# A change to a kernel

A Trainium2 kernel in raw Bass. Each change is traced through the code before it is run; then its result is given, and at the end why.

## The inputs

From the reference program:

~~~python
D_MODEL = 1024
BATCH = 1
SEQ = 256
DEPTH = 2
DEC_BATCH = 1
DEC_SEQ = 32
PAST_LEN = 512
CHUNK = 64
MIX_WIDTH = D_MODEL
C_CONV = MIX_WIDTH // 2
CONV_WIDTH = 31
N_HEADS = 8
HEAD_DIM = (MIX_WIDTH - C_CONV) // N_HEADS
ATT_WIDTH = N_HEADS * HEAD_DIM
N_IDX_HEADS = 8
IDX_DIM = 64
MAX_TOPK = 256
Q_BLOCK = 128
D_FF = 2816
ROPE_THETA = 10000.0
EPS = 1e-6
ATT_SCALE = HEAD_DIM ** -0.5
IDX_SCALE = IDX_DIM ** -0.5
IDX_HEAD_SCALE = N_IDX_HEADS ** -0.5
IN_COLS = 2 * C_CONV + 3 * ATT_WIDTH + N_IDX_HEADS * IDX_DIM + IDX_DIM + N_IDX_HEADS
kernel_name = 'hymba_conformer_dsa_stream_step'
_drawn_inputs = setup_inputs
def setup_inputs(seed: int = 0) -> dict:
    key = jax.random.key(seed)
    ks = jax.random.split(key, 24)
    f32 = jnp.float32
    def nrm(k, shape, scale):
        return jax.random.normal(k, shape, f32) * scale
    def gain(k, shape):
        return 1.0 + 0.02 * jax.random.normal(k, shape, f32)
    return {
        'x_prompt': nrm(ks[0], (BATCH, SEQ, D_MODEL), 1.0),
        'x_sample': nrm(ks[1], (DEC_BATCH, DEC_SEQ, D_MODEL), 1.0),
        'cache_k': nrm(ks[2], (DEPTH, DEC_BATCH, PAST_LEN, N_HEADS, HEAD_DIM), 1.0),
        'cache_v': nrm(ks[3], (DEPTH, DEC_BATCH, PAST_LEN, N_HEADS, HEAD_DIM), 1.0),
        'cache_kidx': nrm(ks[4], (DEPTH, DEC_BATCH, PAST_LEN, IDX_DIM), 1.0),
        'state_conv': nrm(ks[5], (DEPTH, DEC_BATCH, CONV_WIDTH - 1, C_CONV), 0.5),
        'ffn1_norm_pre': gain(ks[6], (DEPTH, D_MODEL)),
        'ffn1_norm_post': gain(ks[7], (DEPTH, D_MODEL)),
        'ffn1_w_up': nrm(ks[8], (DEPTH, D_MODEL, 2 * D_FF), D_MODEL ** -0.5),
        'ffn1_w_down': nrm(ks[9], (DEPTH, D_FF, D_MODEL), D_FF ** -0.5),
        'mix_norm_pre': gain(ks[10], (DEPTH, D_MODEL)),
        'mix_norm_post': gain(ks[11], (DEPTH, D_MODEL)),
        'w_in': nrm(ks[12], (DEPTH, D_MODEL, IN_COLS), D_MODEL ** -0.5),
        'conv_w': nrm(ks[13], (DEPTH, CONV_WIDTH, C_CONV), CONV_WIDTH ** -0.5),
        'conv_b': nrm(ks[14], (DEPTH, C_CONV), 0.02),
        'conv_ln_g': gain(ks[15], (DEPTH, C_CONV)),
        'conv_ln_b': nrm(ks[16], (DEPTH, C_CONV), 0.02),
        'w_out': nrm(ks[17], (DEPTH, MIX_WIDTH, D_MODEL), MIX_WIDTH ** -0.5),
        'ffn2_norm_pre': gain(ks[18], (DEPTH, D_MODEL)),
        'ffn2_norm_post': gain(ks[19], (DEPTH, D_MODEL)),
        'ffn2_w_up': nrm(ks[20], (DEPTH, D_MODEL, 2 * D_FF), D_MODEL ** -0.5),
        'ffn2_w_down': nrm(ks[21], (DEPTH, D_FF, D_MODEL), D_FF ** -0.5),
    }
def setup_inputs(seed=0):
    import zlib
    import numpy as np
    out = dict(_drawn_inputs(seed))
    spreads = {}
    factors = {'ffn2_norm_pre': 3.009, 'ffn2_norm_post': 3.907}
    for name, (base, spread) in spreads.items():
        noise = np.random.default_rng([zlib.crc32(name.encode()), seed]).standard_normal(out[name].shape)
        drawn = base * np.exp(spread * noise) if base else spread * noise
        out[name] = __import__('jax').numpy.asarray(drawn.astype(out[name].dtype))
    for name, factor in factors.items():
        out[name] = (out[name] * factor).astype(out[name].dtype)
    return out
~~~

## The kernel

This version passes the check below. Parts that the changes do not touch are left out, as marked.

~~~python
from contextlib import ExitStack
import numpy as np
import concourse.bass as bass
from concourse import mybir
F32 = mybir.dt.float32
F32R = mybir.dt.float32r
ALU = mybir.AluOpType
ACT = mybir.ActivationFunctionType
P = 128
D = 1024
SEQ = 256
DEC = 32
T = SEQ + DEC
PAST = 512
SKEYS = PAST + DEC
DEPTH = 2
DFF = 2816
KD = D // P
KF = DFF // P
CC = 512
CT = CC // P
TAPS = 31
HIST = TAPS - 1
HEADS = 8
HD = 64
CHUNK = 64
THETA = 10000.0
TOPK_P = min(256, SEQ // 4)
TOPK_S = min(256, SKEYS // 4)
EPS = 1e-6
STRIP = 256
NEG = -1.0e30
BARRED = -1.0e38
TAKEN = -3.0e38
# ... lines 35 to 40 stand in the diff
EXT = HIST + SEQ + HIST + DEC
CO = EXT - HIST
SAMPLE_AT = SEQ + HIST
U_UP, U_DOWN, U_IN, U_OUT = 4 * UP_STEPS, 24, 24, 8
U_LAYER = 2 * (U_UP + U_DOWN) + U_IN + U_OUT
QUAD = P // 4
TQ = (TAPS + 3) // 4
GROUPS = CC // QUAD
SPAN = CO + 4 * (TQ - 1)
SPAN0 = (0, P, T - P)
KEEP_BUSY = 6
MERGED = 5
# ... lines 53 to 55 left out
QI, A, G, Q, K, V = 0, 4, 8, 12, 16, 20
def ffn_unit(f):
    return (f // 2) * U_LAYER + (f % 2) * (U_UP + U_DOWN + U_IN + U_OUT)
def mix_unit(m):
    return m * U_LAYER + U_UP + U_DOWN
def gain(n, l, c):
    return (n * DEPTH + l) * KD + c
def cvec(n, l, ct):
    return 6 * DEPTH * KD + (n * DEPTH + l) * CT + ct
def build(nc, ins, consts, outs):
    (y_prompt, y_sample, prompt_k, prompt_v, prompt_ki, prompt_conv,
     sample_k, sample_v, sample_ki, sample_conv) = outs
    with ExitStack() as ctx:
# ... lines 69 to 71 left out
        at = [0]
        def sb(name, shape, dt=F32):
            size = int(np.prod(shape[1:])) * 4
            t = nc.alloc_sbuf_tensor_at(name, list(shape), dt, offset=BASE + at[0])
            at[0] += (size + 31) // 32 * 32
            assert at[0] <= SIZE - 64, (name, at[0])
            return t
        def sem(name):
            return ctx.enter_context(nc.semaphore(name))
        raw = sb("raw", [P, 2, 8, STRIP])
        whi = sb("whi", [P, 4, 8, P], F32R)
        wlo = sb("wlo", [P, 4, 8, P], F32R)
        x = sb("x", [P, KD, T])
        hh = sb("hh", [P, KD, T], F32R)
        hl = sb("hl", [P, KD, T], F32R)
# ... lines 87 to 103 left out
        proj_at = at[0]
        proj = sb("proj", [P, 24 * T])
        ident = sb("ident", [P, P])
        ones = sb("ones", [P, P])
# ... lines 108 to 110 left out
        par = sb("par", [P, 120])
        tap4 = sb("tap4", [P, DEPTH * GROUPS * TQ])
# ... lines 113 to 129 left out
        at[0] = g_at
# ... lines 131 to 139 left out
        at[0] = kc_at
# ... lines 141 to 146 left out
        at[0] = g_at
        sqx = sb("sqx", [P, KD, T])
        at[0] = rel_at
        prob = sb("prob", [P, 2, SKEYS])
        at[0] = ropa_at
        probP = sb("probP", [P, 4, 384])
        assert at[0] <= kc_at
        at[0] = g_at
        pairT = sb("pairT", [P, 4, 384])
        assert at[0] <= rel_at
        at[0] = proj_at
        krow = sb("krow", [P, 3, CC])
        crow = sb("crow", [HIST, 2, CC])
        assert at[0] <= proj_at + Q * T * 4
        at[0] = proj_at + QI * T * 4
        rep.append(sb("rep1", [P, 4, 2, SPAN]))
        assert at[0] <= proj_at + Q * T * 4
        at[0] = proj_at + Q * T * 4
        kidx = sb("kidx", [P, 4, 2 * HD])
        wtail = sb("wtail", [P, KD, WIDX])
# ... lines 167 to 172 stand in the diff
        assert at[0] <= proj_at + 24 * T * 4
        at[0] = shared_a
        probT = sb("probT", [P, 2, 640])
# ... lines 176 to 183 stand in the diff
        def bank(b, rows=slice(0, P), lo=0, n=T):
            return ps[rows, 512 * b + lo:512 * b + lo + n]
        const_in = sem("const_in")
        ident_in = sem("ident_in")
# ... lines 188 to 193 stand in the diff
        x_T = sem("x_T")
        loaded = [sem("loaded0"), sem("loaded1")]
        hi_ready = sem("hi_ready")
        lo_ready = sem("lo_ready")
        w_used = sem("w_used")
        x_ready = sem("x_ready")
        sq_ready = sem("sq_ready")
# ... lines 201 to 205 left out
        hh_ready = sem("hh_ready")
        hl_ready = sem("hl_ready")
# ... lines 208 to 241 left out
        lg_done = sem("lg_done")
        rel_ready = sem("rel_ready")
        rel_used = sem("rel_used")
        glu_r = sem("glu_r")
        sig_ready = sem("sig_ready")
        u_ready = sem("u_ready")
        st_T = sem("st_T")
# ... lines 249 to 255 stand in the diff
        yc_saved = sem("yc_saved")
        mu_done = sem("mu_done")
        dev_ready = sem("dev_ready")
        csq_ready = sem("csq_ready")
        csq_used = sem("csq_used")
        croot_ready = sem("croot_ready")
        cn_ready = sem("cn_ready")
# ... lines 263 to 286 left out
        ms_ready = sem("ms_ready")
        w_of = {0: ("ffn1_w_up", "ffn1_w_down"), 1: ("ffn2_w_up", "ffn2_w_down")}
        def strip_view(w, l, r0, rows, c0):
            return ins[w][l, r0:r0 + rows, :].rearrange("(k p) n -> p k n", p=P)[:, :, bass.ds(c0, STRIP)]
        block = ctx.enter_context(nc.Block())
        @block.sync
        def _(sp):
            def load(q, wait, src, n=8):
                sp.wait_ge(lo_ready, wait)
                sp.dma_start(raw[:, q, 0:n, :], src).then_inc(loaded[q], 16)
# ... lines 297 to 301 left out
            def down_step(f, i):
                w = w_of[f % 2][1]
                u = ffn_unit(f) + U_UP
                for r in range(6):
                    d, part = divmod(r, 3)
                    load(r % 2, u + 12 * i + 2 * r - 2,
                         strip_view(w, f // 2, part * 8 * P, PARTS[part] * P, (2 * i + d) * STRIP), PARTS[part])
            def in_step(m, i, c0):
                u = mix_unit(m)
                load(0, u + 4 * i - 2, strip_view("w_in", m, 0, D, c0))
                load(1, u + 4 * i, strip_view("w_in", m, 0, D, c0 + STRIP))
            def replicate(b):
                for j in range(4):
# ... lines 315 to 327 stand in the diff
                    m = f // 2
                    up_step(f, 1)
                    sp.wait_ge(crow_ready, 2 * m + 2)
                    sp.wait_ge(krow_ready, 3 * m + 3)
                    sp.dma_start(prompt_conv[m, 0], crow[:, 0, :]).then_inc(late_out, 16)
                    sp.dma_start(sample_conv[m, 0], crow[:, 1, :]).then_inc(late_out, 16)
                    sp.dma_start(prompt_k[m, 0].rearrange("(j p) h d -> p j (h d)", p=P), krow[:, 0:2, :]).then_inc(late_out, 16)
                    sp.dma_start(sample_k[m, 0].rearrange("p h d -> p (h d)"), krow[0:DEC, 2, :]).then_inc(late_out, 16)
                with sp.Fori(2 if f % 2 else 1, UP_STEPS) as i:
                    up_step(f, i)
                if f % 2 == 0:
                    m = f // 2
                    kix = ins["cache_kidx"][m, 0].rearrange("(j p) d -> p j d", p=P)
                    w_tail = ins["w_in"][m].rearrange("(k p) n -> p k n", p=P)[:, :, KI_COL:KI_COL + WIDX]
                    sp.wait_ge(lo_ready, ffn_unit(f) + U_UP - 2)
                    sp.dma_start(wtail[:], w_tail).then_inc(tail_in, 16)
                    sp.dma_start(kidx[:, :, 0:HD], kix).then_inc(kidx_in, 16)
                    sp.dma_start(kidx[:, :, HD:2 * HD], kix).then_inc(kidx_in, 16)
                    sp.dma_start(statein[:], ins["state_conv"][m, 0]).then_inc(state_in, 16)
                with sp.Fori(0, 2) as i:
                    down_step(f, i)
                if f % 2 == 0:
                    in_step(m, 0, QI_COL)
                    in_step(m, 1, 0)
                    sp.wait_ge(x_ready, 8 * (3 * m + 1) + 1)
                    sp.dma_start(kc[:], ins["cache_k"][m, 0].rearrange("(j p) h d -> p j (h d)", p=P)).then_inc(kc_in, 16)
                    sp.dma_start(vc[:], ins["cache_v"][m, 0].rearrange("(j p) h d -> p j (h d)", p=P)).then_inc(vc_in, 16)
                    with sp.Fori(2, 5) as i:
                        in_step(m, i, (i - 1) * 2 * STRIP)
                    sp.wait_ge(u_ready, 4 * m + 4)
                    sp.wait_ge(st_ready, m + 1)
                    sp.wait_ge(kcT_done, 4 * m + 4)
# ... lines 360 to 366 left out
                    sp.wait_ge(vrow_ready, 3 * m + 3)
                    sp.wait_ge(kirow_ready, m + 1)
                    sp.dma_start(prompt_v[m, 0].rearrange("(j p) h d -> p j (h d)", p=P), vrow[:, 0:2, :]).then_inc(rows_out, 16)
                    sp.dma_start(sample_v[m, 0].rearrange("p h d -> p (h d)"), vrow[0:DEC, 2, :]).then_inc(rows_out, 16)
                    sp.dma_start(prompt_ki[m, 0].rearrange("(j p) d -> p j d", p=P), kirow[:, 0:2, :]).then_inc(rows_out, 16)
                    sp.dma_start(sample_ki[m, 0], kirow[0:DEC, 2, :]).then_inc(rows_out, 16)
            for half in range(2):
                cols = slice(half * 512, (half + 1) * 512)
                for tt, (t0, n) in enumerate(TOK):
                    sp.wait_ge(yrow_ready, 3 * half + tt + 1)
                    dst = y_prompt[0, t0:t0 + n, cols] if tt < 2 else y_sample[0, :, cols]
                    sp.dma_start(dst, xrow[0:n, tt, cols]).then_inc(y_out, 16)
            sp.wait_ge(y_out, 16 * 6)
            sp.wait_ge(rows_out, 16 * 4 * DEPTH)
            sp.wait_ge(late_out, 16 * 4 * DEPTH)
        @block.scalar
        def _(act):
# ... lines 384 to 388 left out
            def split_hi(unit, raw_slot, split_slot, half, raw_count, n=8, old=True):
                act.wait_ge(loaded[raw_slot], 16 * raw_count)
                if old:
                    act.wait_ge(w_used, unit - 3)
                act.activation(whi[:, split_slot, 0:n, :], raw[:, raw_slot, 0:n, half * P:(half + 1) * P],
                               ACT.Copy).then_inc(hi_ready, 1)
            def split_quad(u0, i, rel, down_raw=None, old=True):
                q, half = divmod(rel, 2)
                split_hi(u0 + 4 * i + rel, q, rel, half, u0 // 4 + i + 1, 8, old)
            def split_x(s, hq, g, between=None):
                for c in range(KD):
                    if between is not None:
                        between(c)
                    act.wait_ge(x_ready, 8 * s + c + 1)
                    act.activation(hh[:, c, :], x[:, c, :], ACT.Copy, scale=par[:, g + c:g + c + 1]).then_inc(hh_ready, 1)
                    act.activation(sqx[:, c, :], x[:, c, :], ACT.Square).then_inc(sq_ready, 1)
            def pre_root(s):
                act.wait_ge(sx_done, s + 1)
                act.activation(root[:], bank(6), ACT.Sqrt, bias=epsc[:, 0:1], scale=1.0 / D).then_inc(root_ready, 1)
            def post_root(s, half_step):
                k = 4.0 if half_step else 1.0
                act.wait_ge(ss_done, s + 1)
                act.activation(rcol[:], ps[:].rearrange("p (b n) -> p b n", b=8)[:, 5:8, 0], ACT.Sqrt,
                               bias=epsc[:, 1:2] if half_step else epsc[:, 0:1], scale=k / D).then_inc(root_ready, 1)
            def save_y(s, c, b, slot, unit):
                act.wait_ge(w_used, unit + 1)
                act.wait_ge(acc_ready, 9 * s + c + 1)
                act.activation(ysq[:, slot * T:(slot + 1) * T], bank(b), ACT.Square).then_inc(ysq_ready, 1)
                act.activation(y[:, bass.ds(c * T, T)], bank(b), ACT.Copy).then_inc(y_saved, 1)
            def sqrt_table():
                link(act.activation(stat[:, 80:81], epsc[:, 0:1], ACT.Sqrt))
            def ffn(f, s):
                u = ffn_unit(f)
                def up_step(i, first):
                    if first:
                        split_quad(u + 4, i, 0)
                        split_quad(u + 4, i, 1)
                        pre_root(s)
                    for j in range(2):
# ... lines 428 to 430 left out
                        if not first:
                            split_quad(u + 4, i, j)
                    for j in range(2):
                        split_quad(u + 4, i, 2 + j)
                        act.wait_ge(gt_ready, KF * f + 2 * i + j + 1)
                        act.activation(ghi[:, bass.ds((2 * i + j) * T, T)], gt[:, j * T:(j + 1) * T],
                                       ACT.Copy).then_inc(ghi_ready, 1)
# ... lines 438 to 443 stand in the diff
                    jj = j + 4
                    if jj < 12:
                        r, half = divmod(jj, 2)
                        split_hi(ud + 12 * i + jj, r % 2, jj % 4, half, ud // 4 + 3 * i + r // 2 + 1, PARTS[r % 3])
                    elif not last:
                        r, half = divmod(jj - 12, 2)
                        split_hi(ud + 12 * i + jj, r % 2, jj % 4, half, ud // 4 + 3 * i + 3 + r // 2 + 1, 8)
# ... lines 451 to 457 left out
                if f % 2 == 0:
                    act.wait_ge(tail_in, 16 * (f // 2 + 1))
                    act.activation(wthi[:], wtail[:], ACT.Copy).then_inc(tail_hi, 1)
                down_step(1, f == 2 * DEPTH - 1)
                post_root(s, True)
            def save_rows(m, c):
                if c in (1, 2):
                    tt = c - 1
                    act.wait_ge(krow_T, 3 * m + tt + 1)
                    act.activation(krow[:, tt, :], bank(tt, n=CC), ACT.Copy).then_inc(krow_ready, 1)
                if c == 3:
                    act.wait_ge(krow_T, 3 * m + 3)
                    act.activation(krow[0:DEC, 2, :], bank(2, slice(64, 64 + DEC), n=CC), ACT.Copy).then_inc(krow_ready, 1)
                if c in (4, 5):
                    g = c - 4
                    act.wait_ge(crow_T, 2 * m + g + 1)
                    act.activation(crow[:, g, :], bank(2, slice(32 * g, 32 * g + HIST), n=CC), ACT.Copy).then_inc(crow_ready, 1)
            def save_cached(m, c):
# ... lines 476 to 478 left out
                act.activation(kiTs[:, 0:PAST], bank(7, n=PAST), ACT.Copy).then_inc(kiTs_ready, 1)
            def mixer(m, s):
                u = mix_unit(m)
                def save_proj(k, n):
                    act.wait_ge(w_used, u + k + 1)
                    act.activation(proj[:, k * T:(k + 1) * T], bank(PROJ_BANK[k // 4] + k % 4),
                                   ACT.Copy).then_inc(proj_saved, 1)
# ... lines 486 to 490 left out
                act.activation(wiT[HD:WIDX, :], bank(4, slice(HD, WIDX)), ACT.Copy).then_inc(tail_saved, 1)
# ... lines 492 to 497 left out
                act.activation(kiTs[:, PAST:SKEYS], kiT[:, SEQ:T], ACT.Copy).then_inc(kiTs_ready, 1)
                save_proj(A, 0)
                split_next(A)
                for g in range(2):
                    act.wait_ge(lgS_done, 2 * m + g + 1)
                    act.activation(relS[:, g, :], bank(4 + 2 * g, n=SKEYS), ACT.Relu,
                                   scale=(HD * HEADS) ** -0.5).then_inc(relS_ready, 1)
                for h in range(HEADS):
                    b = INDEX_BANKS[h % 4]
                    act.wait_ge(lg_done, 8 * m + h + 1)
                    act.activation(bank(b, n=384), bank(b, n=384), ACT.Relu,
                                   scale=(HD * HEADS) ** -0.5).then_inc(rel_ready, 1)
# ... lines 510 to 571 left out
                def save_att(hp):
                    act.wait_ge(pv_done, 10 * m + (3, 6, 8, 10)[hp])
                    act.activation(y[:, (4 + hp) * T:(4 + hp) * T + SEQ], bank(2 + hp % 2, n=SEQ),
                                   ACT.Copy).then_inc(att_saved, 1)
                    act.wait_ge(att_saved, 5 * m + 2 + hp)
                    act.activation(hh[:, 4 + hp, :], y[:, (4 + hp) * T:(5 + hp) * T], ACT.Copy).then_inc(hh_ready, 1)
# ... lines 578 to 622 left out
                act.activation(cinv[:], bank(7), ACT.Sqrt, bias=epsc[:, 0:1], scale=1.0 / CC).then_inc(croot_ready, 1)
                link(act.activation(stat[:, 80:81], epsc[:, 0:1], ACT.Silu))
                save_att(3)
                for ct in range(CT):
                    act.wait_ge(cn_ready, 4 * m + ct + 1)
                    link(act.activation(y[:, ct * T:(ct + 1) * T], y[:, ct * T:(ct + 1) * T], ACT.Silu,
                                        bias=par[:, cvec(2, m, ct):cvec(2, m, ct) + 1],
                                        scale=par[:, cvec(1, m, ct):cvec(1, m, ct) + 1]))
                    act.activation(hh[:, ct, :], y[:, ct * T:(ct + 1) * T], ACT.Copy).then_inc(hh_ready, 1)
                sqrt_table()
                uo = u + U_IN
                for i in range(2):
                    for j in range(4):
                        if i == 0:
                            split_quad(uo + 4, i, j)
                        save_y(s, 4 * i + j, j if i else 4 + j, j % 2, uo + 4 * i + j)
                        if i:
# ... lines 640 to 665 stand in the diff
                ffn(2 * l, 3 * l)
                split_x(3 * l + 1, 4 * l + 1, gain(2, l, 0), between=lambda c: save_cached(l, c))
                mixer(l, 3 * l + 1)
                split_x(3 * l + 2, 4 * l + 3, gain(4, l, 0), between=lambda c: save_rows(l, c))
                act.wait_ge(rows_out, 16 * 4 * (l + 1))
                ffn(2 * l + 1, 3 * l + 2)
            for n in range(6):
                half, tt = divmod(n, 3)
                act.wait_ge(yT_done, n + 1)
                k = TOK[tt][1]
                act.activation(xrow[0:k, tt, half * 512:(half + 1) * 512], bank(n, slice(0, k), n=512),
                               ACT.Copy).then_inc(yrow_ready, 1)
        @block.vector
        def _(dve):
# ... lines 680 to 684 left out
            def split_lo(unit, raw_slot, split_slot, half, n=8):
                dve.wait_ge(hi_ready, unit + 1)
                cols = slice(half * P, (half + 1) * P)
                dve.tensor_tensor(wlo[:, split_slot, 0:n, :], raw[:, raw_slot, 0:n, cols],
                                  whi[:, split_slot, 0:n, :].bitcast(F32), ALU.subtract).then_inc(lo_ready, 1)
            def split_quad(u0, i, rel):
                q, half = divmod(rel, 2)
                split_lo(u0 + 4 * i + rel, q, rel, half)
            def low_x(hq, g, c):
                dve.wait_ge(hh_ready, 8 * hq + c + 1)
                dve.scalar_tensor_tensor(out=hl[:, c, :], in0=x[:, c, :], scalar=par[:, g + c:g + c + 1],
                                         in1=hh[:, c, :].bitcast(F32), op0=ALU.mult, op1=ALU.subtract).then_inc(hl_ready, 1)
# ... lines 697 to 712 left out
            def split_last(u, half):
                if half == 0:
                    dve.wait_ge(hi_ready, u + 4)
                k = slice(4 * half, 4 * half + 4)
                dve.tensor_tensor(wlo[:, 3, k, :], raw[:, 1, k, P:2 * P], whi[:, 3, k, :].bitcast(F32),
                                  ALU.subtract).then_inc(lo_ready if half else last_lo, 1)
            def residual(s, g, hq_next, g_next, last=None):
# ... lines 720 to 726 left out
                def gained(c):
                    if c >= 2:
                        dve.wait_ge(x_ready, 8 * (s + 1) + c - 1)
                    dve.scalar_tensor_tensor(out=upd[:, (c % 2) * T:(c % 2 + 1) * T], in0=y[:, c * T:(c + 1) * T],
                                             scalar=par[:, g + c:g + c + 1], in1=bank(6, lo=8),
                                             op0=ALU.mult, op1=ALU.mult).then_inc(dve_chain, 1)
# ... lines 733 to 756 left out
            def ffn(f, s, g, hq_next, g_next):
# ... lines 758 to 792 left out
                def down_step(i, last):
                    for d in range(2):
                        for j in range(6):
# ... lines 796 to 799 left out
                            r, half = divmod(jj % 12, 2)
# ... lines 801 to 811 left out
            def mixer(m, s, g, hq_next, g_next):
# ... lines 813 to 956 left out
                def low_mix(k, c):
                    dve.wait_ge(hh_ready, 8 * (4 * m + 2) + k + 1)
                    dve.tensor_tensor(hl[:, c, :], y[:, c * T:(c + 1) * T], hh[:, c, :].bitcast(F32),
                                      ALU.subtract).then_inc(hl_ready, 1)
# ... lines 961 to 971 left out
                for tt, (t0, n) in enumerate(TOK):
                    dve.wait_ge(vrow_T, 3 * m + tt + 1)
                    dve.tensor_scalar(vrow[0:n, tt, :], bank(1 + tt, slice(0, n), n=CC), rtok[0:n, tt:tt + 1], None,
                                      ALU.mult).then_inc(vrow_ready, 1)
# ... lines 976 to 993 left out
                for ct in range(CT):
                    yc = y[:, ct * T:(ct + 1) * T]
                    dve.scalar_tensor_tensor(out=yc, in0=bank(5), scalar=-1.0 / CC, in1=yc,
                                             op0=ALU.mult, op1=ALU.add).then_inc(dev_ready, 1)
# ... lines 998 to 1003 left out
                for ct in range(CT):
                    yc = y[:, ct * T:(ct + 1) * T]
                    dve.tensor_tensor(yc, yc, cinv[:], ALU.mult).then_inc(cn_ready, 1)
                low_mix(3, 7)
                for ct in range(CT):
                    low_mix(4 + ct, ct)
                clear_acc(s)
                for rel in range(4):
                    split_quad(u + U_IN + 4, 0, rel)
                    add_sq(s, rel, rel % 2)
                for rel in range(4):
                    split_quad(u + U_IN + 4, 1, rel)
                    if rel < 3:
                        add_sq(s, 4 + rel, rel % 2)
                residual(s, g, hq_next, g_next)
            dve.memset(ones[:], 1.0)
            dve.memset(epsc[:, 0:1], EPS)
# ... lines 1021 to 1035 stand in the diff
                following = (4 * l + 4, gain(0, l + 1, 0)) if l < DEPTH - 1 else (None, None)
                ffn(2 * l + 1, 3 * l + 2, gain(5, l, 0), *following)
        @block.gpsimd
        def _(pool):
            def split_lo(unit, raw_slot, split_slot, half):
                pool.wait_ge(hi_ready, unit + 1)
                cols = slice(half * P, (half + 1) * P)
                pool.tensor_tensor(wlo[:, split_slot, :, :], raw[:, raw_slot, :, cols],
                                   whi[:, split_slot, :, :].bitcast(F32), ALU.subtract).then_inc(lo_ready, 1)
# ... lines 1045 to 1057 stand in the diff
                if 4 * m + ct >= 2:
                    pool.wait_ge(conv_done, 4 * m + ct - 1)
                n = (m * CT + ct) * 4 * TQ
                eye = stack[:].rearrange("p (o c) -> p o c", o=1).to_broadcast([P, 4 * TQ, QUAD])
                tap = tap4[:, n:n + 4 * TQ].rearrange("p (n o) -> p n o", o=1).to_broadcast([P, 4 * TQ, QUAD])
                pool.tensor_tensor(wconv[:, ct % 2, :, :], eye, tap, ALU.mult).then_inc(wconv_ready, 1)
# ... lines 1064 to 1070 stand in the diff
                pool.wait_ge(lo_ready, u + 4)
                step(u + 4, 0)
                pool.wait_ge(r_ready, 3 * m + 2)
                if m:
                    pool.wait_ge(rope_done, 13 * m)
                pool.tensor_tensor(cosR[:], cosT[:], rinv[:], ALU.mult).then_inc(cos_ready, 1)
                pool.tensor_tensor(sinR[:], sinT[:], rinv[:], ALU.mult).then_inc(cos_ready, 1)
                with pool.Fori(1, 6) as i:
# ... lines 1079 to 1082 left out
        def _(pe):
            def triple(out, slot, k, hi, lo, start, stop):
                pe.matmul(out, wlo[:, slot, k, :], hi, start=start, stop=False)
                pe.matmul(out, whi[:, slot, k, :], lo, start=False, stop=False)
                return pe.matmul(out, whi[:, slot, k, :], hi, start=False, stop=stop)
            def sum_squares(s):
                pe.wait_ge(accx_ready, s + 1)
                pe.matmul(bank(6), ones[:], accx[:], start=True, stop=True).then_inc(sx_done, 1)
# ... lines 1091 to 1132 left out
            def first_step(u0, hq, banks, order=range(KD), s=None, m=None, halves=None, merged=MERGED):
                if halves is None:
                    pe.wait_ge(lo_ready, u0 + 4)
                else:
                    pe.wait_ge(lo_ready, u0 + 3)
                    pe.wait_ge(last_lo, halves)
                if m is not None:
                    pe.wait_ge(tail_lo, m + 1)
                for n, k in enumerate(order[:merged]):
                    if halves is not None and n == 4:
                        pe.wait_ge(lo_ready, u0 + 4)
                    pe.wait_ge(hh_ready, 8 * hq + n + 1)
                    for rel in range(4):
                        pe.matmul(bank(banks[rel]), wlo[:, rel, k, :], hh[:, k, :], start=(n == 0), stop=False)
                        pe.matmul(bank(banks[rel]), whi[:, rel, k, :], hh[:, k, :], start=False, stop=False)
                    pe.wait_ge(hl_ready, 8 * hq + n + 1)
                    for rel in range(4):
                        pe.matmul(bank(banks[rel]), whi[:, rel, k, :], hl[:, k, :], start=False, stop=False)
                    if m is not None:
                        tail(k)
                if m is not None:
                    for k in range(merged, KD):
                        pe.wait_ge(hl_ready, 8 * hq + k + 1)
                        last = tail(k)
                    last.then_inc(tail_done, 1)
                for rel in range(4):
                    for n, k in enumerate(order[merged:], merged):
                        if rel == 0:
                            pe.wait_ge(hl_ready, 8 * hq + n + 1)
                        last = triple(bank(banks[rel]), rel, k, hh[:, k, :], hl[:, k, :], False, n == KD - 1)
                    last.then_inc(w_used, 1)
                    if rel == (3 if m is None else 2) and s is not None:
                        sum_squares(s)
            def up_step(f, i, second=False):
                u = ffn_unit(f)
                for rel in range(4):
                    if second and f % 2 and rel < 3:
                        if rel < 2:
                            pe.wait_ge(krow_ready, 3 * (f // 2) + rel + 1)
                        else:
                            pe.wait_ge(crow_ready, 2 * (f // 2) + 2)
                    pe.wait_ge(lo_ready, u + 4 * i + rel + 1)
                    if rel == 3 or not second:
                        pe.wait_ge(gr_ready if rel < 2 else up_ready, KF * f + 2 * i + rel % 2 - 1)
                    for k in range(KD):
                        last = triple(bank(rel), rel, k, hh[:, k, :], hl[:, k, :], k == 0, k == KD - 1)
                    last.then_inc(w_used, 1)
            def down_step(f, s, i, first):
                ud = ffn_unit(f) + U_UP
                for d in range(2):
                    for part in range(3):
                        for col in range(2):
                            j = 6 * d + 2 * part + col
                            pe.wait_ge(lo_ready, ud + 12 * i + j + 1)
                            if part == 0:
                                if first:
                                    pe.wait_ge(gr_ready if d == 0 else up_ready, KF * f + KF)
                                else:
                                    pe.wait_ge(y_saved, 8 * s + 4 * i + 2 * d + col - 3)
                            if first and d == 0 and col == 0:
                                pe.wait_ge(glo_ready, KF * f + 8 * part + PARTS[part])
                            for k in range(PARTS[part]):
                                kk = 8 * part + k
# ... lines 1196 to 1206 stand in the diff
            def mixer(m, s, hq):
                u = mix_unit(m)
                def in_part(j, b, ks):
                    for k in ks:
                        last = triple(bank(b), j % 4, k, hh[:, k, :], hl[:, k, :], k == 0, k == KD - 1)
                    if ks[-1] == KD - 1:
                        last.then_inc(w_used, 1)
                def in_unit(j, b):
                    pe.wait_ge(lo_ready, u + j + 1)
                    in_part(j, b, range(KD))
# ... lines 1217 to 1475 left out
                pe.wait_ge(dev_ready, 4 * m + 4)
                pe.wait_ge(croot_ready, m + 1)
                uo = u + U_IN
                first_step(uo, 4 * m + 2, (4, 5, 6, 7), (4, 5, 6, 7, 0, 1, 2, 3))
                for rel in range(4):
                    pe.wait_ge(lo_ready, uo + 4 + rel + 1)
                    for k in range(KD):
# ... lines 1483 to 1507 stand in the diff
                ffn(2 * l + 1, 3 * l + 2, 4 * l + 3)
            for n in range(6):
                half, tt = divmod(n, 3)
                pe.wait_ge(x_ready, 8 * 6 + 4 * (half + 1))
                t0, k = TOK[tt]
                for c in range(4):
                    last = pe.transpose(bank(n, slice(0, k), c * P, P), x[:, 4 * half + c, t0:t0 + k], ident[:])
                last.then_inc(yT_done, 1)
_INS = ["x_prompt", "x_sample", "cache_k", "cache_v", "cache_kidx", "state_conv", "ffn1_norm_pre",
        "ffn1_norm_post", "ffn1_w_up", "ffn1_w_down", "mix_norm_pre", "mix_norm_post", "w_in", "conv_w", "conv_b",
        "conv_ln_g", "conv_ln_b", "w_out", "ffn2_norm_pre", "ffn2_norm_post", "ffn2_w_up", "ffn2_w_down"]
_OUTS = [(1, SEQ, D), (1, DEC, D), (DEPTH, 1, SEQ, HEADS, HD), (DEPTH, 1, SEQ, HEADS, HD), (DEPTH, 1, SEQ, HD),
         (DEPTH, 1, HIST, CC), (DEPTH, 1, DEC, HEADS, HD), (DEPTH, 1, DEC, HEADS, HD), (DEPTH, 1, DEC, HD),
         (DEPTH, 1, HIST, CC)]
def shape_constants():
# ... lines 1523 to 1526 left out
    half = np.arange(P) % (HD // 2)
# ... lines 1528 to 1533 left out
    return {"ident": np.eye(P, dtype=f), "swap": swap, "stack": np.tile(np.eye(DEC, dtype=f), (4, 1)),
            "cosT": np.ascontiguousarray(np.cos(angle).astype(f)[:, half].T),
            "sinT": np.ascontiguousarray(np.sin(angle).astype(f)[:, half].T)}
def kernel(**inputs):
# ... lines 1538 to 1540 left out
    arrays, ins, consts = {}, {}, {}
    for name in _INS:
        a = np.ascontiguousarray(inputs[name])
        arrays[f"in_{name}"] = a
        ins[name] = nc.dram_tensor(f"in_{name}", a.shape, mybir.dt.from_np(a.dtype), kind="ExternalInput").ap()
    for name, a in shape_constants().items():
        arrays[f"const_{name}"] = a
        consts[name] = nc.dram_tensor(f"const_{name}", a.shape, F32, kind="ExternalInput").ap()
# ... lines 1549 to 1552 left out
~~~

## The check

Each version is built for the chip and then run in the instruction-level simulator with its race detector on. The run must end, and the outputs must be finite and agree with the reference within bounds. A version can fail by a data race, a semaphore race, a deadlock, NaN or inf, wrong values, a read of memory that it has not written, or a refusal by the build. The simulator fills memory that was never written with NaN and refuses most reads of bytes that still belong to an earlier tile.

## Change 1, to the kernel above

~~~diff
--- before.py
+++ after.py
@@ -35,6 +35,9 @@
 assert TOPK_P % 8 == 0 and TOPK_S % 8 == 0
 TOK = [(0, 128), (128, 128), (256, 32)]
 UP_STEPS = DFF // STRIP
+HEAD_BANK = (0, 1, 2, 6)
+LOW_SPLIT = 3
+WARM_UP = 10
 QI_COL = 5 * CC
 KI_COL = QI_COL + CC
 WIDX = HD + HEADS
@@ -167,6 +170,8 @@
         assert at[0] <= proj_at + K * T * 4
         at[0] = proj_at + K * T * 4
         kiTs = sb("kiTs", [P, SKEYS])
+        taprow = sb("taprow", [P, DEPTH, P])
+        assert at[0] <= proj_at + V * T * 4
         at[0] = proj_at + V * T * 4
         wthi = sb("wthi", [P, KD, WIDX], F32R)
         wtlo = sb("wtlo", [P, KD, WIDX], F32R)
@@ -176,8 +181,9 @@
         assert at[0] <= g_at
         at[0] = g_at
         xrow = sb("xrow", [P, 3, D])
+        gain0 = sb("gain0", [KD, P])
+        par0 = sb("par0", [P, KD])
         prow = sb("prow", [120, P])
-        trow = sb("trow", [TQ, DEPTH, GROUPS, 4, QUAD])
         sqx0 = sb("sqx0", [P, KD, T])
         assert at[0] <= g_end
         ps = ctx.enter_context(nc.psum_tensor("ps", [P, 8 * 512], F32))
@@ -188,6 +194,11 @@
         taps_in = sem("taps_in")
         taps_T = sem("taps_T")
         x_in = sem("x_in")
+        xcol_in = [sem(f"xcol_in{b}") for b in range(4)]
+        gate0_in = sem("gate0_in")
+        up0_in = sem("up0_in")
+        gain0_in = sem("gain0_in")
+        head_lo = sem("head_lo")
         par_in = sem("par_in")
         par_T = sem("par_T")
         par_ready = sem("par_ready")
@@ -249,7 +260,7 @@
         st_ready = sem("st_ready")
         crow_T = sem("crow_T")
         crow_ready = sem("crow_ready")
-        trow_zero = sem("trow_zero")
+        taprow_zero = sem("taprow_zero")
         rep_in = [sem("rep_in0"), sem("rep_in1")]
         wconv_ready = sem("wconv_ready")
         conv_done = sem("conv_done")
@@ -315,13 +326,36 @@
                     for g in range(4):
                         sp.dma_start(rep[b][QUAD * j:QUAD * (j + 1), g, :, :],
                                      ext[QUAD * g:QUAD * (g + 1), 2 * b:2 * b + 2, j:j + SPAN]).then_inc(rep_in[b], 16)
+            def x_block(b):
+                cols = slice(2 * b * P, 2 * (b + 1) * P)
+                sp.dma_start(xrow[:, 0:2, cols],
+                             ins["x_prompt"][0, :, cols].rearrange("(j p) d -> p j d", p=P)).then_inc(xcol_in[b], 16)
+            def first_unit(rel, signal):
+                q, half = divmod(rel, 2)
+                w = ins["ffn1_w_up"][0].rearrange("(k p) n -> p k n", p=P)
+                sp.dma_start(raw[:, q, :, half * P:(half + 1) * P],
+                             w[:, :, bass.ds(q * DFF + half * P, P)]).then_inc(signal, 16)
             for f in range(2 * DEPTH):
                 if f == 0:
-                    sp.dma_start(xrow[:, 0:2, :], ins["x_prompt"][0].rearrange("(j p) d -> p j d", p=P)).then_inc(x_in, 16)
+                    x_block(0)
                     sp.dma_start(xrow[0:DEC, 2, :], ins["x_sample"][0]).then_inc(x_in, 16)
-                    sp.wait_ge(ident_in, 16)
-                    sp.dma_start(raw[:, 0], strip_view("ffn1_w_up", 0, 0, D, 0)).then_inc(loaded[0], 16)
-                    sp.dma_start(raw[:, 1], strip_view("ffn1_w_up", 0, 0, D, DFF)).then_inc(loaded[1], 16)
+                    first_unit(0, gate0_in)
+                    x_block(1)
+                    first_unit(1, loaded[0])
+                    x_block(2)
+                    x_block(3)
+                    first_unit(2, up0_in)
+                    first_unit(3, loaded[1])
+                    for n, name in enumerate(("ffn1_norm_pre", "ffn1_norm_post", "mix_norm_pre", "mix_norm_post",
+                                              "ffn2_norm_pre", "ffn2_norm_post")):
+                        r = gain(n, 0, 0)
+                        sp.dma_start(prow[r:r + DEPTH * KD, :],
+                                     ins[name].rearrange("l (c p) -> (l c) p", p=P)).then_inc(par_in, 16)
+                    for n, name in enumerate(("conv_b", "conv_ln_g", "conv_ln_b")):
+                        r = cvec(n, 0, 0)
+                        sp.dma_start(prow[r:r + DEPTH * CT, :],
+                                     ins[name].rearrange("l (c p) -> (l c) p", p=P)).then_inc(par_in, 16)
+                    sp.wait_ge(head_lo, 4)
                 else:
                     up_step(f, 0)
                 if f % 2:
@@ -438,6 +472,9 @@
                 up_step(0, True)
                 with act.Fori(1, UP_STEPS) as i:
                     up_step(i, False)
+                if f == 0:
+                    act.wait_ge(taps_T, 1)
+                    act.activation(tap4[:], bank(5, n=DEPTH * GROUPS * TQ), ACT.Copy).then_inc(par_ready, 1)
                 sqrt_table()
                 ud = u + U_UP
                 def ahead(i, j, last):
@@ -640,26 +677,32 @@
                             split_quad(uo + 4, i, j)
                 post_root(s, False)
             act.dma_start(ident[:], consts["ident"]).then_inc(ident_in, 16)
-            for n, name in enumerate(("ffn1_norm_pre", "ffn1_norm_post", "mix_norm_pre", "mix_norm_post",
-                                      "ffn2_norm_pre", "ffn2_norm_post")):
-                r = gain(n, 0, 0)
-                act.dma_start(prow[r:r + DEPTH * KD, :], ins[name].rearrange("l (c p) -> (l c) p", p=P)).then_inc(par_in, 16)
-            for n, name in enumerate(("conv_b", "conv_ln_g", "conv_ln_b")):
-                r = cvec(n, 0, 0)
-                act.dma_start(prow[r:r + DEPTH * CT, :], ins[name].rearrange("l (c p) -> (l c) p", p=P)).then_inc(par_in, 16)
+            act.dma_start(gain0[:], ins["ffn1_norm_pre"][0].rearrange("(c p) -> c p", p=P)).then_inc(gain0_in, 16)
+            def head_hh(c):
+                act.wait_ge(x_ready, c + 1)
+                act.activation(hh[:, c, :], x[:, c, :], ACT.Copy, scale=par0[:, c:c + 1]).then_inc(hh_ready, 1)
+            def head_hi(rel, landed):
+                q, half = divmod(rel, 2)
+                act.wait_ge(landed, 16)
+                act.activation(whi[:, rel, :, :], raw[:, q, :, half * P:(half + 1) * P], ACT.Copy).then_inc(hi_ready, 1)
             act.wait_ge(par_T, 1)
-            act.activation(par[:], bank(6, n=120), ACT.Copy).then_inc(par_ready, 1)
+            act.activation(par0[:], bank(3, n=KD), ACT.Copy).then_inc(par_ready, 1)
             act.wait_ge(par_ready, 1)
-            for c in range(KD):
-                act.wait_ge(x_ready, c + 1)
-                act.activation(hh[:, c, :], x[:, c, :], ACT.Copy, scale=par[:, c:c + 1]).then_inc(hh_ready, 1)
-            act.wait_ge(ms_ready, 1)
-            for rel in range(4):
-                split_quad(0, 0, rel, old=False)
+            head_hh(0)
+            head_hi(0, gate0_in)
+            head_hh(1)
+            head_hi(1, loaded[0])
+            for c in range(2, 5):
+                head_hh(c)
+            head_hi(2, up0_in)
+            for c in range(5, KD):
+                head_hh(c)
+            head_hi(3, loaded[1])
+            act.wait_ge(par_T, 2)
+            act.activation(par[:], bank(7, n=120), ACT.Copy).then_inc(par_ready, 1)
+            act.wait_ge(par_ready, 2)
             for c in range(KD):
                 act.activation(sqx0[:, c, :], x[:, c, :], ACT.Square).then_inc(sq_ready, 1)
-            act.wait_ge(taps_T, 1)
-            act.activation(tap4[:], bank(1, n=DEPTH * GROUPS * TQ), ACT.Copy).then_inc(par_ready, 1)
             for l in range(DEPTH):
                 if l:
                     split_x(3 * l, 4 * l, gain(0, l, 0))
@@ -1021,15 +1064,27 @@
             dve.memset(epsc[:, 1:2], 4.0 * EPS)
             dve.memset(ext[:, :, EXT:EXT + 1], 0.0)
             dve.memset(ext[:, :, 0:HIST], 0.0).then_inc(ms_ready, 1)
+            def head_copy(c):
+                dve.wait_ge(x_T, c + 1)
+                dve.tensor_copy(x[:, c, :], bank(HEAD_BANK[c % 4])).then_inc(x_ready, 1)
+            def head_hl(c):
+                dve.wait_ge(hh_ready, c + 1)
+                dve.wait_ge(x_ready, c + 1)
+                dve.scalar_tensor_tensor(out=hl[:, c, :], in0=x[:, c, :], scalar=par0[:, c:c + 1],
+                                         in1=hh[:, c, :].bitcast(F32), op0=ALU.mult, op1=ALU.subtract).then_inc(hl_ready, 1)
+            def head_low(rel):
+                dve.wait_ge(hi_ready, rel + 1)
+                q, half = divmod(rel, 2)
+                dve.tensor_tensor(wlo[:, rel, 0:LOW_SPLIT, :], raw[:, q, 0:LOW_SPLIT, half * P:(half + 1) * P],
+                                  whi[:, rel, 0:LOW_SPLIT, :].bitcast(F32), ALU.subtract).then_inc(lo_ready, 1)
             for c in range(KD):
-                dve.wait_ge(x_T, c + 1)
-                dve.tensor_copy(x[:, c, :], bank(c % 4)).then_inc(x_ready, 1)
-            dve.wait_ge(par_ready, 1)
-            dve.wait_ge(x_ready, KD)
-            for c in range(KD):
-                low_x(0, gain(0, 0, 0), c)
-            for rel in range(4):
-                split_quad(0, 0, rel)
+                head_copy(c)
+                if c:
+                    head_hl(c - 1)
+                if c in (1, 2, 5, 7):
+                    head_low((1, 2, 5, 7).index(c))
+            head_hl(KD - 1)
+            dve.wait_ge(par_ready, 2)
             for l in range(DEPTH):
                 ffn(2 * l, 3 * l, gain(1, l, 0), 4 * l + 1, gain(2, l, 0))
                 mixer(l, 3 * l + 1, gain(3, l, 0), 4 * l + 3, gain(4, l, 0))
@@ -1045,13 +1100,19 @@
             def step(u0, i):
                 for rel in range(4):
                     split_lo(u0 + 4 * i + rel, rel // 2, rel, rel % 2)
-            pool.memset(trow[:], 0.0).then_inc(trow_zero, 1)
-            pool.wait_ge(trow_zero, 1)
+            for rel in range(4):
+                pool.wait_ge(hi_ready, rel + 1)
+                q, half = divmod(rel, 2)
+                pool.tensor_tensor(wlo[:, rel, LOW_SPLIT:KD, :], raw[:, q, LOW_SPLIT:KD, half * P:(half + 1) * P],
+                                   whi[:, rel, LOW_SPLIT:KD, :].bitcast(F32), ALU.subtract).then_inc(head_lo, 1)
+            pool.memset(taprow[:], 0.0).then_inc(taprow_zero, 1)
+            pool.wait_ge(taprow_zero, 1)
             for l in range(DEPTH):
-                for j in range(4):
-                    n = len(range(j, TAPS, 4))
-                    pool.dma_start(trow[0:n, l, :, j, :],
-                                   ins["conv_w"][l, j:TAPS:4, :].rearrange("k (g c) -> k g c", c=QUAD)).then_inc(taps_in, 16)
+                for q in range(TQ):
+                    n = min(4, TAPS - 4 * q)
+                    pool.dma_start(taprow[q:P:TQ, l, 0:n * QUAD].rearrange("g (j c) -> g j c", c=QUAD),
+                                   ins["conv_w"][l, 4 * q:4 * q + n, :].rearrange("j (g c) -> g j c",
+                                                                                  c=QUAD)).then_inc(taps_in, 16)
             for name, dst in (("swap", swap), ("cosT", cosT), ("sinT", sinT), ("stack", stack)):
                 pool.dma_start(dst[:], consts[name]).then_inc(const_in, 16)
             def conv_weights(m, ct):
@@ -1064,7 +1125,7 @@
             for m in range(DEPTH):
                 u = mix_unit(m)
                 if m == 0:
-                    pool.wait_ge(par_ready, 2)
+                    pool.wait_ge(par_ready, 3)
                     pool.wait_ge(const_in, 16 * 4)
                 conv_weights(m, 0)
                 conv_weights(m, 1)
@@ -1196,11 +1257,56 @@
                                 last = triple(bank(2 * d + col), j % 4, k, ghi[:, kk * T:(kk + 1) * T],
                                               glo[:, kk * T:(kk + 1) * T], kk == 0, kk == KF - 1)
                             last.then_inc(w_used, 1)
+            def x_chunk(c):
+                if c % 2 == 0:
+                    pe.wait_ge(xcol_in[c // 2], 16)
+                if c >= 4:
+                    pe.wait_ge(x_ready, c - 3)
+                for tt, (t0, n) in enumerate(TOK):
+                    last = pe.transpose(bank(HEAD_BANK[c % 4], lo=t0, n=n), xrow[0:n, tt, c * P:(c + 1) * P], ident[0:n, 0:n])
+                last.then_inc(x_T, 1)
+            def head_step():
+                banks = (4, 5, 7, 3)
+                for k in range(KD):
+                    pe.wait_ge(hh_ready, k + 1)
+                    for rel in range(2):
+                        if k == 0:
+                            pe.wait_ge(lo_ready, rel + 1)
+                        if k == LOW_SPLIT:
+                            pe.wait_ge(head_lo, rel + 1)
+                        pe.matmul(bank(banks[rel]), wlo[:, rel, k, :], hh[:, k, :], start=(k == 0), stop=False)
+                        pe.matmul(bank(banks[rel]), whi[:, rel, k, :], hh[:, k, :], start=False, stop=False)
+                    if k + 4 < KD:
+                        x_chunk(k + 4)
+                    pe.wait_ge(hl_ready, k + 1)
+                    for rel in range(2):
+                        last = pe.matmul(bank(banks[rel]), whi[:, rel, k, :], hl[:, k, :], start=False, stop=(k == KD - 1))
+                        if k == KD - 1:
+                            last.then_inc(w_used, 1)
+                pe.wait_ge(par_in, 16 * 9)
+                pe.transpose(bank(7, n=120), prow[:], ident[0:120, 0:120]).then_inc(par_T, 1)
+                pe.wait_ge(par_ready, 2)
+                for rel in range(2, 4):
+                    pe.wait_ge(lo_ready, rel + 1)
+                    for k in range(KD):
+                        if k == LOW_SPLIT:
+                            pe.wait_ge(head_lo, rel + 1)
+                        last = triple(bank(banks[rel]), rel, k, hh[:, k, :], hl[:, k, :], k == 0, k == KD - 1)
+                    last.then_inc(w_used, 1)
+                sum_squares(0)
             def ffn(f, s, hq):
-                first_step(ffn_unit(f), hq, (4, 5, 7, 3), s=s, halves=3 * f // 2 - 1 if f and f % 2 == 0 else None, merged=6)
+                if f == 0:
+                    head_step()
+                else:
+                    first_step(ffn_unit(f), hq, (4, 5, 7, 3), s=s, halves=3 * f // 2 - 1 if f % 2 == 0 else None, merged=6)
                 up_step(f, 1, second=True)
                 with pe.Fori(2, UP_STEPS) as i:
                     up_step(f, i)
+                if f == 0:
+                    pe.wait_ge(taps_in, 16 * TQ * DEPTH)
+                    for l in range(DEPTH):
+                        last = pe.transpose(bank(5, lo=l * P, n=P), taprow[:, l, :], ident[:])
+                    last.then_inc(taps_T, 1)
                 down_step(f, s, 0, True)
                 down_step(f, s, 1, False)
                 sum_y(s, None if f % 2 else f // 2)
@@ -1483,25 +1589,15 @@
                         last = triple(bank(rel), rel, k, hh[:, k, :], hl[:, k, :], k == 0, k == KD - 1)
                     last.then_inc(w_used, 1)
                 sum_y(s, rows=m)
+            pe.wait_ge(ms_ready, 1)
+            for _ in range(WARM_UP):
+                pe.matmul(bank(6, n=P), ones[:], ones[:], start=True, stop=True)
             pe.wait_ge(ident_in, 16)
-            pe.wait_ge(x_in, 32)
-            for c in range(KD):
-                if c >= 4:
-                    pe.wait_ge(x_ready, c - 3)
-                for tt, (t0, n) in enumerate(TOK):
-                    last = pe.transpose(bank(c % 4, lo=t0, n=n), xrow[0:n, tt, c * P:(c + 1) * P], ident[0:n, 0:n])
-                last.then_inc(x_T, 1)
-            pe.wait_ge(par_in, 16 * 9)
-            pe.transpose(bank(6, n=120), prow[:], ident[0:120, 0:120]).then_inc(par_T, 1)
-            pe.wait_ge(taps_in, 16 * 4 * DEPTH)
-            pe.wait_ge(x_ready, 6)
-            for n in range(DEPTH * GROUPS):
-                last = pe.transpose(bank(1, lo=TQ * n, n=TQ),
-                                    trow[:, n // GROUPS, n % GROUPS].rearrange("k j c -> k (j c)"), ident[0:TQ, 0:TQ])
-            last.then_inc(taps_T, 1)
-            pe.wait_ge(ms_ready, 1)
-            pe.wait_ge(par_ready, 1)
-            pe.wait_ge(x_ready, KD)
+            pe.wait_ge(gain0_in, 16)
+            pe.transpose(bank(3, n=KD), gain0[:], ident[0:KD, 0:KD]).then_inc(par_T, 1)
+            pe.wait_ge(x_in, 16)
+            for c in range(4):
+                x_chunk(c)
             for l in range(DEPTH):
                 ffn(2 * l, 3 * l, 4 * l)
                 mixer(l, 3 * l + 1, 4 * l + 1)
~~~

### Trace

1. Hunks in order.
 - Constants `HEAD_BANK`, `LOW_SPLIT=3` and `WARM_UP=10`.
 - `taprow` after `kiTs` in the K part of `proj`.
 - `gain0` and `par0` enter the g region; `trow` leaves, so `sqx0` moves.
 - Semaphores `xcol_in` (4), `gate0_in`, `up0_in`, `gain0_in`, `head_lo`; `taprow_zero` replaces `trow_zero`.
 - SP: x in four column blocks, first weights in four units, `prow` loads, `head_lo` wait.
 - ACT: tap copy from bank 5 after the up loop, and a new head.
 - DVE: interleaved head.
 - Pool: high rows of `wlo`, then taps; its wait becomes `par_ready` 3.
 - PE: `x_chunk`, `head_step`, tap transposes, warm-up, gain transpose.

2. Space. The K part starts at 20·288·4 = 23040 and ends at 27648. `kiTs` takes 2176 bytes and `taprow` 1024, so 3200 of 4608 is used. In the g region: `xrow` 0–12288, `gain0` to 12800, `par0` to 12832, `prow` to 13344, `sqx0` to 22560. The old layout reached 38400 there, so the `g_end` assert holds.

3. Does `sqx0` now collide with `ghi`? If `ghi` starts the region, chunk 0 lies on `xrow` and chunks 11–19 lie on `par0`, `prow` and `sqx0`. Each `ghi` write waits for `gt_ready`, and ACT passes `pre_root(0)` before its first one. That needs `sx_done`, hence `accx_ready`, hence the sum over the squares. PE's reads of `xrow` and `prow` precede `sum_squares(0)` in its program, and DVE's `par0` reads precede its sum. The exact position of `ghi` is in left-out lines, but this chain covers the early writes.

4. Input loads. `x_block(b)` writes 256 columns and raises `xcol_in[b]`; `x_chunk` waits at c = 0, 2, 4, 6 for blocks 0 to 3. `x_in` now has one DMA and the wait is 16. `first_unit(rel)` takes source column q·2816 + half·128 into the matching half of `raw[:, q]`, the same bytes as the former strips. `loaded[0]` and `loaded[1]` each get 16 here, so the later count for unit 4, `u0//4 + i + 1 = 2`, still means 32. `par_in` still gets nine DMAs.

5. Gains. `gain0` [8,128] transposes to bank 3 as [128,8], and ACT copies it to `par0` and waits `par_ready` 1. Column c holds gain c·128+p, which equals `gain(0,0,c)`. DVE reads `par0` only after `hh_ready`, which ACT raises after that wait.

6. Can the head deadlock? PE issues chunks 0–3. ACT does hh0, hi0, hh1, hi1, hh2–4, hi2, hh5–7, hi3. DVE does copy0; copy1, hl0, low0; copy2, hl1, low1; copy3, hl2; copy4, which needs `x_T` 5. PE at k=0 needs hh 1 and lo 2, both available by then, and issues chunk 4. Copy5 needs PE k=1, after hl 1. DVE then reaches hl4 and low2, with hh 5 and hi 3 coming from ACT once x 5 exists. Copy6 follows k=2. Copy7 follows k=3, which needs `head_lo` 1 and 2 from Pool after hi 1 and 2. hl6 needs hh 7; low3 needs hi 4, which follows hh7 on x 8, raised by copy7. No cycle.

7. Tail of the head. PE k=7 waits hl 8, which DVE gives. The parameter transpose raises `par_T` to 2; ACT copies bank 7 and raises `par_ready` to 2, which PE and DVE both await. PE then runs rel 2 and 3 with `lo_ready` 3, 4 and `head_lo` 3, 4. ACT squares next, DVE sums, and `sum_squares(0)` proceeds. Complete.

8. Banks. Chunk 4 reuses bank 0 after `x_ready` 1, and chunk 7 reuses bank 6 after `x_ready` 4. Warm-up and chunk 3 in bank 6 are both PE writes. `sum_squares(0)` writes bank 6 after hh 8, which follows copy7. Bank 3 is rewritten by rel 3, long after ACT's `par0` read, which precedes hh 1. Bank 7 is rewritten only after `par_ready` 2. Accumulation in banks 4 and 5 is interleaved with transposes into other banks, and the Trainium skill says the start flag clears only the output's own bank, so the partial sums stay.

9. Weight slots. Pool and DVE write disjoint rows 3:8 and 0:3 of `wlo`. PE waits `head_lo` rel+1 before k=3 and raises `w_used` afterwards, so ACT's reuse of `whi` waits for Pool's read too. Could SP overwrite `raw` under Pool? SP waits `head_lo` 4, then `lo_ready` for its next strip. Closed. The removed ACT wait on `ms_ready` guarded later `epsc` use; ACT now follows `x_ready` from later DVE work, and PE keeps its own wait before `ones`.

10. Taps. For q=0, n=4; for q=7, rows 28–30 give n=3 and the memset supplies the zero fourth quarter. Destination partition is 8g+q, 16 rows, column 32j+c. The transpose gives row 32j+c, column 128l+8g+q, equal to the old TQ·n+k layout with tap 4q+j. Sixteen DMAs give 256, matching `16 * TQ * DEPTH`. The partition step of 8 sits in dim 0 of a DMA pattern; the skill's DMA page restricts only later dims. The memset is awaited through `taprow_zero`.

11. Bank 5 at the tap transposes: its gate result was unit 1. The last up step i=10 waited `gr_ready` 19 and 20, so that reader is finished. ACT waits `taps_T` after its up loop, and nothing that PE needs for step 10 stands behind that wait. `down_step` uses banks 0–3. `sum_y` later reaches bank 5 only after the saved y squares, which ACT makes after the tap copy. DVE's write of the K part over `taprow` also comes after ACT's `taps_T` wait.

12. Pool waits `par_ready` 3: `par0`, `par` and `tap4` give exactly three, in ACT order. It needs this only at the mixer, and neither ffn 0 nor the tap transposes depend on Pool work behind it. Banks 0–2 of the second up step are free, since hh 8 implies all eight DVE copies.

13. No fault found. The riskiest new access is Pool's split of `raw`/`whi` beside SP's reload, closed by `sp.wait_ge(head_lo, 4)` and PE's `head_lo` waits. Next is the stepped-partition tap DMA, where the remaining doubt is how the tools treat it. The forecast is a pass.

Verdict before the run: it passes the check (chance of passing: 83 in 100).

### Result

The version passed the check.

## Why change 1 passed

A near version failed with a data race:

~~~text
PsumBankConflict: PSUM bank conflict (core 0): Activation READ(ps) and the earlier DVE READ(ps) both use PSUM bank 0, partitions 0-31, and nothing orders them: the earlier instruction is DVE instruction #6 and engine Activation is only synchronized with DVE instructions through #5.
Prior Instruction I-2329 : DVE TensorCopy wait:S[x_T]>=1 out=[dt.float32@x_52_set:[[2304, 128], [1, 288]]] in=[dt.float32@ps_set:[[4096, 128], [1, 288]]]  update:S[x_ready]++1
[cut]
~~~

From that version to this one:

~~~diff
--- before.py
+++ after.py
@@ -680,6 +680,6 @@
             act.dma_start(gain0[:], ins["ffn1_norm_pre"][0].rearrange("(c p) -> c p", p=P)).then_inc(gain0_in, 16)
             def head_hh(c):
-                act.wait_ge(x_T, c + 1)
-                act.activation(hh[:, c, :], bank(HEAD_BANK[c % 4]), ACT.Copy, scale=par0[:, c:c + 1]).then_inc(hh_ready, 1)
+                act.wait_ge(x_ready, c + 1)
+                act.activation(hh[:, c, :], x[:, c, :], ACT.Copy, scale=par0[:, c:c + 1]).then_inc(hh_ready, 1)
             def head_hi(rel, landed):
                 q, half = divmod(rel, 2)
@@ -702,5 +702,4 @@
             act.activation(par[:], bank(7, n=120), ACT.Copy).then_inc(par_ready, 1)
             act.wait_ge(par_ready, 2)
-            act.wait_ge(x_ready, KD)
             for c in range(KD):
                 act.activation(sqx0[:, c, :], x[:, c, :], ACT.Square).then_inc(sq_ready, 1)
@@ -1264,5 +1263,4 @@
                 if c >= 4:
                     pe.wait_ge(x_ready, c - 3)
-                    pe.wait_ge(hh_ready, c - 3)
                 for tt, (t0, n) in enumerate(TOK):
                     last = pe.transpose(bank(HEAD_BANK[c % 4], lo=t0, n=n), xrow[0:n, tt, c * P:(c + 1) * P], ident[0:n, 0:n])
~~~

The place most likely to break was the head's hand-over of x from PSUM. Each `x_chunk(c)` fills one bank of `HEAD_BANK`, and here DVE alone reads it, by `dve.tensor_copy(x[:, c, :], bank(HEAD_BANK[c % 4])).then_inc(x_ready, 1)`. ACT waits `act.wait_ge(x_ready, c + 1)` and then reads the SBUF tensor `x[:, c, :]`. Its read follows DVE's finished bank read and touches no head bank.

In the near version ACT waited `x_T` and read `bank(HEAD_BANK[c % 4])`, while DVE's TensorCopy waited `S[x_T]>=1` on the same data. One PE increment released both. The message names the pair: an Activation read and a DVE read, bank 0, partitions 0-31, with Activation synchronized only through DVE #5. The deciding rule is in the message and the PSUM skill page: two engines on one bank and quadrant need an order, two reads included.

With DVE as sole reader, `pe.wait_ge(x_ready, c - 3)` suffices before chunk 4 refills bank 0 and before chunk 7 refills bank 6. The near version's extra `hh_ready` wait there ordered only PE against ACT. Its `x_ready` wait before the squares is implied now by `head_hh(7)`, which waits 8.

The trace in hindsight. Step 8 decided it, with step 6: banks are refilled only after `x_ready`, and the head has no cycle. Neither step asked whether ACT and DVE read one bank together, the fault of the near version; step 6 only places hh7 "on x 8".

Step 2 is false in "20·288·4 = 23040 and ends at 27648". `K` is 16 and `V` is 20, so the part runs from 18432 to 23040. Its size, 4608, and the use, 3200, stand.

Steps 3, 9 and 11 lean on left-out lines: `ghi`'s place, the sum of squares, SP's `up_step`, `sum_y`. The pass settles step 13's doubt about the stepped-partition tap DMA for the build and simulator only; on a chip it is not run.

To carry over. When a change lets a second engine consume a PSUM result, check whether both readers are released by the same producer semaphore; ScalarE and VectorE reads of one bank and quadrant need an order between them, or the second should read the SBUF copy after the first engine's increment.
